# A change to a kernel

A Trainium2 kernel in Tile for eight cores. Each change is traced through the code before it is run; then its result is given, and at the end why.

## The inputs

From the reference program:

~~~python
D_MODEL = 1024
BATCH = 1
SEQ = 256
DEPTH = 2
HEAD_DIM = 64
N_HEADS = D_MODEL // HEAD_DIM
H_FOX = N_HEADS // 4
H_DSA = N_HEADS // 4
H_DIL = N_HEADS // 4
H_MOBA = N_HEADS - H_FOX - H_DSA - H_DIL
IDX_HEADS = 8
IDX_DIM = 32
DSA_TOPK = 256
DIL_PATTERNS = ((128, 1), (512, 4), (2048, 16))
MOBA_BLOCK = 256
MOBA_TOPK = 3
Q_BLOCK = 128
MOBA_Q_BLOCK = 64
D_FF = 4 * D_MODEL
ROPE_THETA = 10000.0
LN_EPS = 1e-5
DEEPNORM_ALPHA = (2.0 * DEPTH) ** 0.25
DEEPNORM_BETA = (8.0 * DEPTH) ** -0.25
ATTN_SCALE = HEAD_DIM ** -0.5
SPLIT_SIZES = (
    H_FOX * HEAD_DIM, H_FOX * HEAD_DIM, H_FOX * HEAD_DIM, H_FOX,
    H_DSA * HEAD_DIM, H_DSA * HEAD_DIM, H_DSA * HEAD_DIM,
    IDX_HEADS * IDX_DIM, IDX_DIM, IDX_HEADS,
    H_DIL * HEAD_DIM, H_DIL * HEAD_DIM, H_DIL * HEAD_DIM,
    H_MOBA * HEAD_DIM, H_MOBA * HEAD_DIM, H_MOBA * HEAD_DIM,
)
D_IN = sum(SPLIT_SIZES)
kernel_name = "hymba_style_fox_dsa_dilated_moba_trunk"
F32 = jnp.float32
def setup_float32(seed: int = 0) -> dict:
    key = jax.random.key(0)
    ks = jax.random.split(key, 11)
    nrm = jax.random.normal
    x = nrm(ks[0], (BATCH, SEQ, D_MODEL), F32)
    w_in = nrm(ks[1], (DEPTH, D_MODEL, D_IN), F32) * D_MODEL ** -0.5
    b_f = 3.0 + 0.5 * nrm(ks[2], (DEPTH, H_FOX), F32)
    w_o = nrm(ks[3], (DEPTH, D_MODEL, D_MODEL), F32) * (D_MODEL ** -0.5 * DEEPNORM_BETA)
    ln1_g = 1.0 + 0.02 * nrm(ks[4], (DEPTH, D_MODEL), F32)
    ln1_b = 0.02 * nrm(ks[5], (DEPTH, D_MODEL), F32)
    w_up = nrm(ks[6], (DEPTH, D_MODEL, D_FF), F32) * D_MODEL ** -0.5
    w_down = nrm(ks[7], (DEPTH, D_FF, D_MODEL), F32) * (D_FF ** -0.5 * DEEPNORM_BETA)
    ln2_g = 1.0 + 0.02 * nrm(ks[8], (DEPTH, D_MODEL), F32)
    ln2_b = 0.02 * nrm(ks[9], (DEPTH, D_MODEL), F32)
    return {"x": x, "w_in": w_in, "b_f": b_f, "w_o": w_o, "ln1_g": ln1_g, "ln1_b": ln1_b,
            "w_up": w_up, "w_down": w_down, "ln2_g": ln2_g, "ln2_b": ln2_b}
def setup_float32(seed=0):
    import zlib
    import numpy as np
    out = dict(_drawn_inputs(seed))
    spreads = {}
    factors = {'b_f': 27.544}
    for name, (base, spread) in spreads.items():
        noise = np.random.default_rng([zlib.crc32(name.encode()), seed]).standard_normal(out[name].shape)
        drawn = base * np.exp(spread * noise) if base else spread * noise
        out[name] = __import__('jax').numpy.asarray(drawn.astype(out[name].dtype))
    for name, factor in factors.items():
        out[name] = (out[name] * factor).astype(out[name].dtype)
    return out
def setup_inputs():
    return {k: jnp.asarray(v).astype(jnp.bfloat16) for k, v in setup_float32(0).items()}
~~~

## The kernel

This version passes the check below.

~~~python
import math
import numpy as np
import ml_dtypes
import concourse.bass as bass
from concourse import mybir
ALL = ("core_a", "core_b", "hbm")
G = [list(range(8))]
BF = mybir.dt.bfloat16
F32 = mybir.dt.float32
ACT = mybir.ActivationFunctionType
ALU = mybir.AluOpType
AX = mybir.AxisListType
NEG = -1.0e30
EPS = 1e-5
ALPHA = 4.0 ** 0.25
T = 256
D = 1024
EARLY = ["IDENT", "REPL", "SELL", "MASKH", "KCS", "SELM"]
EARLY_COLS = [128, 128, 32, 16, 256, 256]
LATE = ["COS", "SIN", "PERM"]
LATE_COLS = [256, 256, 128]
BIAS = ["CAUS", "DHI", "DLO"]
BIAS_COLS = [256, 256, 256]
FP = ["CMASK", "SELF"]
FP_COLS = [128, 128]
OWN = ["COSI", "SINI"]
OWN_COLS = [32, 32]
def _place(names, cols, which):
    out, off = {}, 0
    for n, c in zip(names, cols):
        out[n] = (which, off, off + c)
        off += c
    return out, off
P_EARLY, N_EARLY = _place(EARLY, EARLY_COLS, 0)
P_LATE, N_LATE = _place(LATE, LATE_COLS, 1)
P_FP, N_FP = _place(FP, FP_COLS, 2)
P_OWN, N_OWN = _place(OWN, OWN_COLS, 3)
P_BIAS, N_BIAS = _place(BIAS, BIAS_COLS, 4)
PLACE = {**P_EARLY, **P_LATE, **P_FP, **P_OWN, **P_BIAS}
def input_shard_spec():
    return {
        "w_up": (None, None, ALL),
        "w_down": (None, ALL, None),
    }
def _tables():
    arrs = [np.zeros((8, 128, n), np.float64) for n in (N_EARLY, N_LATE, N_FP, N_OWN, N_BIAS)]
    t = np.arange(T)
    p = np.arange(128)
    inv64 = 10000.0 ** (-np.arange(32) / 32.0)
    inv32 = 10000.0 ** (-np.arange(16) / 16.0)
    for r in range(8):
        kind = r // 2
        def b(n, rows=slice(None)):
            which, lo_, hi_ = PLACE[n]
            return arrs[which][r, rows, lo_:hi_]
        if kind == 0:
            b("COS")[:] = 1.0
        else:
            ang = inv64[p % 32][:, None] * t[None, :]
            b("COS")[:] = np.cos(ang)
            b("SIN")[:] = np.sin(ang) * np.where((p % 64) < 32, 1.0, -1.0)[:, None]
        q, k = (32 * r + p % 32)[:, None], t[None, :]
        causal = k <= q
        cnt = (causal & (q - k <= 128)) * 1 + (causal & ((q - k) % 4 == 0)) + (causal & ((q - k) % 16 == 0))
        dil = np.where(cnt > 0, np.log(np.maximum(cnt, 1)), NEG)
        hi = dil.astype(ml_dtypes.bfloat16).astype(np.float64)
        b("DHI")[:] = hi
        b("DLO")[:] = np.where(dil > -1, dil - hi, 0.0)
        b("CAUS")[:] = np.where(causal, 0.0, NEG)
        b("PERM")[p, (p // 64) * 64 + (p % 64 + 32) % 64] = 1.0
        b("IDENT")[p, p] = 1.0
        b("REPL")[p % 32, p] = 1.0
        b("SELL")[p, p % 32] = 1.0
        for g in range(2):
            b("MASKH")[p, g * 8 + 4 * g + p // 32] = 1.0
        for c in range(2):
            b("SELM")[32 * c + p % 32, 128 * c + p] = 1.0
        e = np.arange(32)
        angk = inv32[e % 16][:, None] * t[None, :]
        b("KCS", slice(0, 32))[:] = np.cos(angk)
        b("KCS", slice(32, 64))[:] = np.sin(angk) * np.where(e < 16, -1.0, 1.0)[:, None]
        rows = np.arange(64)
        kk = (rows // 32)[:, None] * 128 + np.arange(128)[None, :]
        qq = 32 * r + (rows % 32)[:, None]
        b("CMASK", slice(0, 64))[:] = np.where(kk <= qq, -kk * 1e-30, NEG)
        own = 32 * r + np.arange(32)
        ango = own[:, None] * inv32[e % 16][None, :]
        b("COSI", slice(0, 32))[:] = np.cos(ango)
        b("SINI", slice(0, 32))[:] = np.sin(ango) * np.where(e < 16, -1.0, 1.0)[None, :]
        for h in range(4):
            b("SELF")[64 + h, 32 * h:32 * h + 32] = 1.0
    return arrs[0].astype(ml_dtypes.bfloat16), arrs[1].astype(ml_dtypes.bfloat16), \
        arrs[2].astype(np.float32), arrs[3].astype(np.float32), arrs[4].astype(ml_dtypes.bfloat16)
def kernel(tc, ins, outs):
    nc = tc.nc
    tabs = [nc.inline_tensor(a, name=f"tab{i}") for i, a in enumerate(_tables())]
    pid = nc.partition_id()
    x_d = ins["x"].rearrange("a t d -> (a t) d")
    w_in, w_o, w_up, w_dn = ins["w_in"], ins["w_o"], ins["w_up"], ins["w_down"]
    kind = pid // 2
    par = pid % 2
    off_q = kind * 768 + ((kind + 3) // 4) * 4 + (kind // 2) * 296 + par * 128
    with tc.sbuf_pool(name="w", bufs=1) as wp, tc.sbuf_pool(name="act", bufs=1) as ap, \
            tc.sbuf_pool(name="one", bufs=1) as one, tc.psum_pool(name="ps", bufs=7) as pp, \
            tc.psum_pool(name="warm", bufs=1) as pw, \
            tc.manual_schedule(engines={mybir.EngineType.PE, mybir.EngineType.SP, mybir.EngineType.DVE, mybir.EngineType.Activation}):
        def ps(dt=F32):
            return pp.tile([128, 512 if dt == F32 else 1024], dt, tag="ps", name="ps")
        def after(dma, inst):
            if inst is not None:
                tc.add_manual_dep(dma.ins, inst.ins.name,
                                  mybir.DependencyInfo(mybir.DependencyClass.Sync, mybir.DependencyReason.DATA),
                                  reason="load window")
        W = [{}, {}]
        def load_qkv(l, nms, gate=None):
            wl = w_in[l].rearrange("(o p) c -> p o c", p=128)
            for nm in nms:
                W[l][nm] = wp.tile([128, 8, 128], BF, name=f"w{nm}{l}")
                after(nc.sync.dma_start(out=W[l][nm][:], in_=wl[:, :, bass.ds(off_q + "qkv".index(nm) * 256, 128)]), gate)
        def load_proj(l, gate=None):
            d = W[l]
            wl = w_in[l].rearrange("(o p) c -> p o c", p=128)
            d["idx"] = wp.tile([128, 8, 296], BF, name=f"widx{l}")
            d["kif"] = wp.tile([128, 8, 68], BF, name=f"wkif{l}")
            after(nc.sync.dma_start(out=d["idx"][:], in_=wl[:, :, 1540:1836]), gate)
            d["fa"] = wp.tile([128, 8, 4], BF, name=f"wfa{l}")
            if l == 1:
                nc.sync.dma_start(out=d["fa"][:], in_=wl[:, :, 768:772])
            nc.gpsimd.tensor_copy(d["kif"][:, :, 0:32], d["idx"][:, :, 256:288])
            nc.gpsimd.tensor_copy(d["kif"][:, :, 32:48], d["idx"][:, :, 272:288])
            nc.gpsimd.tensor_copy(d["kif"][:, :, 48:64], d["idx"][:, :, 256:272])
            if l == 1:
                join_fa(1)
        def join_fa(l):
            nc.gpsimd.tensor_copy(W[l]["kif"][:, :, 64:68], W[l]["fa"][:])
        def load_mat(l, nm, src, n, c, pieces, gate=None, part=None):
            if nm not in W[l]:
                W[l][nm] = wp.tile([128, n, c], BF, name=f"w{nm}{l}")
            t = W[l][nm]
            src = src.rearrange("(o p) c -> p o c", p=128)
            step = n // pieces
            for i in part if part is not None else range(pieces):
                sl = slice(i * step, (i + 1) * step)
                after(nc.sync.dma_start(out=t[:, sl, :], in_=src[:, sl, :]), gate)
        xown_r = one.tile([32, D], BF, name="xown_r")
        nc.sync.dma_start(out=xown_r[:], in_=x_d[bass.ds(pid * 32, 32), :])
        tb_s = []
        for nm, n, dt_ in (("ce", N_EARLY, BF), ("cl", N_LATE, BF), ("cf", N_FP, F32), ("ci", N_OWN, F32), ("cb", N_BIAS, BF)):
            tb_s.append(one.tile([128, n], dt_, name=nm))
        def load_tab(eng, i, rows=128):
            eng.dma_start(out=tb_s[i][0:rows, :], in_=tabs[i][bass.ds(pid, 1), 0:rows, :].rearrange("a p c -> (a p) c"))
        nc.vector.memset(tb_s[2][:], 0.0)
        load_tab(nc.scalar, 0)
        load_proj(0)
        xrow = one.tile([128, 2, D], BF, name="xrow")
        nc.sync.dma_start(out=xrow[:, 1, :], in_=x_d[128:256, :])
        load_qkv(0, "k")
        load_tab(nc.sync, 1)
        load_qkv(0, "q")
        load_qkv(0, "v")
        load_tab(nc.sync, 4, 32)
        nc.scalar.dma_start(out=xrow[:, 0, :], in_=x_d[0:128, :])
        load_tab(nc.scalar, 3, 32)
        nc.scalar.dma_start(out=W[0]["fa"][:], in_=w_in[0].rearrange("(o p) c -> p o c", p=128)[:, :, 768:772])
        join_fa(0)
        nc.scalar.preload_act_table_set("natural_log_exp_and_others")
        load_tab(nc.scalar, 2, 68)
        H = slice(64, 68)
        bfb = one.tile([128, 2], BF, name="bfb")
        nc.gpsimd.dma_start(out=bfb[H, :], in_=ins["b_f"].rearrange("l c -> c l"))
        vecs = one.tile([64, 128], BF, name="vecs")
        for i, nm in enumerate(("ln1_g", "ln1_b", "ln2_g", "ln2_b")):
            nc.gpsimd.dma_start(out=vecs[16 * i:16 * i + 16, :], in_=ins[nm].rearrange("l (o p) -> (l o) p", p=128))
        load_mat(0, "o", w_o[0], 8, D, 8, part=(4, 5))
        brow = one.tile([64, 2, 256], BF, name="brow")
        for j in range(2):
            nc.gpsimd.dma_start(out=brow[32 * j:32 * j + 32], in_=ins["ln2_b"][1:2, :].rearrange("l (i j d) -> l j i d", i=2, j=2)[:, j].to_broadcast([32, 2, 256]))
        def C(n, rows=slice(None)):
            which, lo, hi = PLACE[n]
            return tb_s[which][rows, lo:hi]
        R32 = slice(0, 32)
        R64 = slice(0, 64)
        ident = C("IDENT")
        onesr = one.tile([128, T], F32, name="onesr")
        nc.vector.memset(onesr[:], 1.0)
        fr = one.tile([128, T], F32, name="fr")
        fl = one.tile([128, T], F32, name="fl")
        fs = one.tile([128, T], F32, name="fs")
        nc.gpsimd.memset(fs[:], 0.0)
        tri = one.tile([128, T], F32, name="tri")
        nc.gpsimd.affine_select(out=tri[:], in_=onesr[:], pattern=[[1, T]], compare_op=ALU.is_ge, fill=0.0,
                                base=0, channel_multiplier=-1)
        qs = []
        for l in range(2):
            qs_l = one.tile([128, 8, 2, 32], BF, name=f"qs{l}")
            nc.gpsimd.memset(qs_l[:], 0.0)
            qs.append(qs_l)
        onesd = one.tile([128, 128], BF, name="onesd")
        nc.gpsimd.memset(onesd[:], 1.0 / D)
        aid = one.tile([128, 128], BF, name="aid")
        nc.gpsimd.tensor_scalar(aid[:], ident, ALPHA, None, ALU.mult)
        filler = one.tile([128, 512], BF, name="filler")
        nc.vector.memset(filler[:], 0.0)
        def warm(n, cols=512):
            wt = pw.tile([128, 512], F32, tag="warm", name="wt")
            mms = [nc.tensor.matmul(wt[:, 0:cols], filler[:, 0:128], filler[:, 0:cols], start=True, stop=True) for _ in range(n)]
            return mms[-1]
        warm(9)
        xo = []
        for i in range(2):
            tp = ps(BF)
            for o in range(4):
                oo = 4 * i + o
                nc.tensor.transpose(tp[:, 32 * o:32 * o + 32], xown_r[:, 128 * oo:128 * oo + 128], ident[0:32, 0:32])
            xo_i = one.tile([128, 4, 32], BF, name=f"xo_in{i}")
            nc.vector.tensor_copy(xo_i[:].rearrange("p o t -> p (o t)"), tp[:, 0:128])
            xo.append(xo_i)
        xT = []
        for i in range(2):
            xT_i = one.tile([128, 8, 4, 32], BF, name=f"xT_in{i}")
            xT.append(xT_i)
        def transpose_x(s):
            for i in range(2):
                tp = ps(BF)
                for o in range(4):
                    oo = 4 * i + o
                    nc.tensor.transpose(tp[:, 128 * o:128 * o + 128], xrow[:, s, 128 * oo:128 * oo + 128], ident)
                dst = xT[i][:, 4 * s:4 * s + 4, :, :].rearrange("p r o t -> p o r t")
                src = tp[:, 0:512].rearrange("p (o r t) -> p o r t", o=4, r=4)
                (nc.vector.tensor_copy if i == 0 else nc.scalar.copy)(dst, src)
        gb = one.tile([128, 4, 2, 8], F32, name="gb")
        gbb = one.tile([128, 2, 8], BF, name="gbb")
        bff = one.tile([128, 2], F32, name="bff")
        nbff = one.tile([128, 2], F32, name="nbff")
        def prep_vectors():
            gbp = ps(BF)
            nc.tensor.transpose(gbp[:, 0:64], vecs[:], ident[0:64, 0:64])
            nc.vector.tensor_copy(gb[:].rearrange("p a l o -> p (a l o)"), gbp[:, 0:64])
            nc.gpsimd.tensor_copy(gbb[:], gb[:, 1])
        stream = [0]
        def exchange(dst, src, **kw):
            stream[0] += 1
            with tc.collective(replica_groups=G, shared_outs=[dst[:]], sems=1, stream=f"s{stream[0]}") as cc:
                (recv,) = cc.sems
                inc = cc.remote_dma_broadcast_einops(dst[:], src[:], remote_sem=recv, **kw)
                cc.wait_inc(recv, inc, acquire=[dst[:]])
        def gather_x(halves, nm):
            out = []
            for i in range(2):
                full = one.tile([128, 8, 4, 32], BF, name=f"{nm}{i}")
                exchange(full, halves[i], repeat="R p o t -> S p R o t")
                out.append(full)
            return out
        def flat(t):
            return t[:].rearrange("p o t -> p (o t)")
        def layer_norm(parts, l, which, nm):
            z = ap.tile([128, 8, 32], BF, name="z")
            sq = ap.tile([128, 8, 32], BF, name="sq")
            for i, (bank, lo, hi) in enumerate(parts):
                src = bank[:, 0:32 * (hi - lo)].rearrange("p (o t) -> p o t", t=32)
                if i == 0:
                    nc.vector.tensor_copy(z[:, lo:hi], src)
                    nc.vector.tensor_tensor(sq[:, lo:hi], z[:, lo:hi], z[:, lo:hi], ALU.mult)
                else:
                    nc.scalar.copy(z[:, lo:hi], src)
                    nc.scalar.activation(sq[:, lo:hi], src, ACT.Square)
            st, st2 = ps(), ps()
            if which == 0:
                warm(1)
            for o in range(8):
                nc.tensor.matmul(st[:, 0:32], onesd[:], z[:, o, :], start=(o == 0), stop=(o == 7))
            for o in range(8):
                mm = nc.tensor.matmul(st2[:, 0:32], onesd[:], sq[:, o, :], start=(o == 0), stop=(o == 7))
            sh = [128, 4, 32]
            ms = ap.tile([128, 32], F32, name="ms")
            m2 = ap.tile([128, 32], F32, name="m2")
            nc.scalar.activation(m2[:], st[:, 0:32], ACT.Square)
            nc.scalar.copy(ms[:], st[:, 0:32])
            var = ap.tile([128, 32], F32, name="var")
            lv = ap.tile([128, 32], F32, name="lv")
            rs = ap.tile([128, 32], F32, name="rs")
            zc, zg, xn, full = [], [], [], []
            fold = which == 0
            last = which == 1 and l == 1
            for i in range(2):
                zc.append(ap.tile(sh, F32, name=f"zc{i}"))
                zg.append(ap.tile(sh, BF if last else F32, name=f"zg{i}"))
                xn.append(one.tile(sh, BF, name=f"{nm}{i}"))
            def center(eng, i):
                eng.tensor_tensor(zc[i][:], z[:, 4 * i:4 * i + 4], ms[:].unsqueeze(1).to_broadcast(sh), ALU.subtract)
            def gain(eng, i):
                gi = gb[:, 2 * which, l, 4 * i:4 * i + 4]
                eng.tensor_tensor(zg[i][:], zc[i][:], gi.unsqueeze(2).to_broadcast(sh), ALU.mult)
            def shift(eng, dst, src, i):
                bi = gb[:, 2 * which + 1, l, 4 * i:4 * i + 4]
                eng.tensor_tensor(dst[:], src[:], bi.unsqueeze(2).to_broadcast(sh), ALU.add)
            center(nc.gpsimd, 1)
            gain(nc.gpsimd, 1)
            nc.vector.scalar_tensor_tensor(var[:], st2[:, 0:32], EPS, m2[:], ALU.add, ALU.subtract)
            center(nc.vector, 0)
            nc.scalar.activation(lv[:], var[:], ACT.Ln)
            gain(nc.vector, 0)
            if last:
                nc.scalar.activation(rs[:], lv[:], ACT.Exp, scale=-0.5)
                rsT = ap.tile([64, 32], F32, name="rsT")
                nc.vector.transpose(rsT[:], rs[R64, :])
                warm(4)
                return zg, rsT
            nc.scalar.activation(rs[:], lv[:], ACT.Exp, scale=-0.5)
            rb_ = rs[:].unsqueeze(1).to_broadcast(sh)
            if fold:
                for i in range(2):
                    nc.vector.tensor_tensor(xn[i][:], zg[i][:], rb_, ALU.mult)
                for i in range(2):
                    full.append(one.tile(sh, BF, name=f"{nm}b{i}"))
                    shift(nc.gpsimd, full[i], xn[i], i)
            else:
                zr = [ap.tile(sh, F32, name=f"zr{i}") for i in range(2)]
                for i in range(2):
                    nc.vector.tensor_tensor(zr[i][:], zg[i][:], rb_, ALU.mult)
                    shift(nc.vector, xn[i], zr[i], i)
            warm(6)
            return xn, full
        o_gate = None
        for l in range(2):
            w = W[l]
            ip, wip = ps(), ps()
            for o in range(8):
                mm = nc.tensor.matmul(ip[0:32, 0:256], xo[o // 4][:, o % 4, :],
                                      w["idx"][:, o, 0:256], start=(o == 0), stop=(o == 7))
                nc.tensor.matmul(wip[0:32, 0:8], xo[o // 4][:, o % 4, :], w["idx"][:, o, 288:296], start=(o == 0), stop=(o == 7))
                fmm = mm if o == 0 else fmm
            if l == 1:
                load_mat(1, "o", w_o[1], 8, D, 8, gate=fmm, part=(4, 5, 6, 7, 0))
                warm(1)
            wi = ap.tile([32, 8], BF, name="wi")
            nc.scalar.copy(wi[:], wip[0:32, 0:8])
            s3 = [32, 8, 32]
            s4 = [32, 8, 2, 16]
            ra = ap.tile(s3, F32, name="ra")
            rb = ap.tile(s4, F32, name="rb")
            qi3 = ip[0:32, 0:256].rearrange("p (h e) -> p h e", h=8)
            qi4 = ip[0:32, 0:256].rearrange("p (h g e) -> p h g e", h=8, g=2)
            if l == 0:
                transpose_x(0)
                transpose_x(1)
            nc.vector.tensor_tensor(ra[:], qi3, C("COSI", R32).unsqueeze(1).to_broadcast(s3), ALU.mult)
            sn = C("SINI", R32).rearrange("p (g e) -> p g e", g=2)
            nc.vector.tensor_tensor(rb[:], qi4[:, :, ::-1, :], sn.unsqueeze(1).to_broadcast(s4), ALU.mult)
            wp_ = ps()
            nc.tensor.matmul(wp_[:, 0:8], C("REPL", R32), wi[:], start=True, stop=True)
            wm = ap.tile([128, 2, 8], F32, name="wm")
            nc.vector.tensor_tensor(wm[:], C("MASKH").rearrange("p (g h) -> p g h", g=2),
                                    wp_[:, 0:8].unsqueeze(1).to_broadcast([128, 2, 8]), ALU.mult)
            qir = ap.tile(s3, BF, name="qir")
            nc.vector.tensor_tensor(qir[:], ra[:], rb[:].rearrange("p h g e -> p h (g e)"), ALU.add)
            wc = ap.tile([128, 2], F32, name="wc")
            nc.vector.tensor_reduce(wc[:], wm[:], AX.X, ALU.add)
            qiT = ap.tile([64, 256], BF, name="qiT")
            nc.vector.transpose(qiT[0:32, :], qir[:].rearrange("p h e -> p (h e)"))
            nc.scalar.copy(qiT[32:64, :], qiT[0:32, :])
            def project(nm, out, part=range(8)):
                mms = [nc.tensor.matmul(out, w[nm][:, o, :], xT[o // 4][:, :, o % 4, :], start=(o == 0), stop=(o == 7)) for o in part]
                return mms[len(mms) // 2]
            kp = ps()
            project("kif", kp[0:68, 0:256])
            kk = ap.tile([64, 256], BF, name="kk")
            nc.vector.tensor_tensor(kk[:], kp[R64, 0:256], C("KCS", R64), ALU.mult)
            Lw = ap.tile([128, 2, 32], BF, name="Lw")
            for g in range(2):
                nc.vector.tensor_scalar(Lw[:, g, :], C("SELL"), wc[:, g:g + 1], None, ALU.mult)
            fn = ap.tile([128, 256], F32, name="fn")
            def rope(nm):
                p_ = ps()
                a1 = ap.tile([128, 256], BF, name=nm + "a1")
                a2 = ap.tile([128, 256], BF, name=nm + "a2")
                def proj(part):
                    project(nm, p_[:, 0:256], part)
                def cos():
                    nc.vector.tensor_tensor(a1[:], p_[:, 0:256], C("COS"), ALU.mult)
                def sin():
                    nc.vector.tensor_tensor(a2[:], p_[:, 0:256], C("SIN"), ALU.mult)
                pb = ap.tile([128, 256], BF, name=nm + "pb")
                def copy():
                    nc.scalar.copy(pb[:], p_[:, 0:256])
                def cos_copy():
                    nc.vector.tensor_tensor(a1[:], pb[:], C("COS"), ALU.mult)
                def sin_copy():
                    nc.vector.tensor_tensor(a2[:], pb[:], C("SIN"), ALU.mult)
                def join():
                    r_ = ps()
                    nc.tensor.matmul(r_[:, 0:256], ident, a1[:], start=True, stop=False)
                    nc.tensor.matmul(r_[:, 0:256], C("PERM"), a2[:], start=False, stop=True)
                    return r_
                return (proj, cos, sin, join) if nm == "k" else (proj, copy, cos_copy, sin_copy, join)
            kown = one.tile([128, 256], BF, name=f"kown{l}")
            kall = one.tile([128, 8, 256], BF, name=f"kall{l}")
            qall = one.tile([128, 8, 2, 32], BF, name=f"qall{l}")
            vown = one.tile([128, 2, 128], BF, name=f"vown{l}")
            vall = one.tile([128, 8, 2, 128], BF, name=f"vall{l}")
            def send_k(rk):
                nc.scalar.copy(kown[:], rk[:, 0:256])
                exchange(kall, kown, repeat="R p k -> S p R k")
            def send_q(rq):
                for j in range(2):
                    hs = slice(64 * j, 64 * j + 64)
                    nc.scalar.mul(qs[l][hs, :, j, :], rq[hs, 0:256].rearrange("p (r t) -> p r t", r=8), 0.125)
                exchange(qall, qs[l], rearrange="R p S j t -> S p R j t")
            vT = ap.tile([128, 256], BF, name="vT")
            def project_v():
                vp = ps()
                return vp, project("v", vp[:, 0:256])
            def send_v(vp):
                nc.scalar.copy(vT[:], vp[:, 0:256])
                vtp = ps(BF)
                for c in range(2):
                    mm = nc.tensor.transpose(vtp[:, 128 * c:128 * c + 128], vT[:, 128 * c:128 * c + 128], ident)
                nc.scalar.copy(vown[:].rearrange("p s e -> p (s e)"), vtp[:, 0:256])
                exchange(vall, vown, repeat="R p c e -> S p R c e")
                return mm
            rel = ap.tile([128, 2, 256], BF, name="rel")
            isps = [ps(), ps()]
            def index_scores():
                for g in range(2):
                    nc.tensor.matmul(isps[g][:, 0:256], qiT[:, 128 * g:128 * g + 128], kk[:], start=True, stop=True)
            def index_relu():
                nc.scalar.activation(rel[:, 0, :], isps[0][:, 0:256], ACT.Relu)
                nc.vector.tensor_scalar(rel[:, 1, :], isps[1][:, 0:256], 0.0, None, ALU.max)
            fe = ap.tile([128, 256], F32, name="fe")
            lfe = ap.tile([128, 2, 128], F32, name="lfe")
            def forget_gate():
                if l == 0:
                    nc.scalar.copy(bff[H, :], bfb[H, :])
                    nc.scalar.mul(nbff[H, :], bfb[H, :], -1.0)
                nc.scalar.activation(fn[H, :], kp[H, 0:256], ACT.Abs, bias=bff[H, l:l + 1])
                nc.scalar.activation(fr[H, :], kp[H, 0:256], ACT.Relu, bias=nbff[H, l:l + 1], scale=-1.0)
            def forget():
                nc.scalar.activation(fe[H, :], fn[H, :], ACT.Exp, scale=-1.0)
                nc.scalar.activation(fl[H, :], fe[H, :], ACT.Ln, bias=1.0)
                nc.gpsimd.tensor_tensor(fs[H, :], fr[H, :], fl[H, :], ALU.add)
            def forget_rows():
                lp = ps()
                for c in range(2):
                    mm = nc.tensor.matmul(lp[:, 128 * c:128 * c + 128], fs[:, 128 * c:128 * c + 128], C("SELF"), start=True, stop=True)
                nc.scalar.copy(lfe[:].rearrange("p c q -> p (c q)"), lp[:, 0:256])
                return mm
            sc = ap.tile([64, 128], F32, name="sc")
            scp = ps()
            def index_sum_mm():
                for c in range(2):
                    for g in range(2):
                        nc.tensor.matmul(scp[32 * c:32 * c + 32, 0:128], Lw[:, g, :], rel[:, g, 128 * c:128 * c + 128],
                                         start=(g == 0), stop=(g == 1))
            def index_sum_add():
                nc.vector.tensor_tensor(sc[:], scp[0:64, 0:128], C("CMASK", R64), ALU.add)
            def index_sum():
                index_sum_mm()
                index_sum_add()
            top = ap.tile([64, 64], F32, name="top")
            wk = ap.tile([64, 128], F32, name="wk")
            def top_max(i):
                nc.vector.max(top[:, 8 * i:8 * i + 8], (sc if i == 0 else wk)[:])
            def top_drop(i):
                nc.vector.match_replace(wk[:], top[:, 8 * i:8 * i + 8], (sc if i == 0 else wk)[:], -3.0e38)
            def top_rounds(lo, hi):
                for i in range(lo, hi):
                    top_max(i)
                    top_drop(i)
            msk = ap.tile([64, 128], BF, name="msk")
            def threshold(steps):
                tb = ap.tile([64, 64], F32, name="tb")
                nc.vector.tensor_copy(tb[0:32, :], top[32:64, ::-1])
                steps[0]()
                nc.vector.tensor_copy(tb[32:64, :], top[0:32, ::-1])
                steps[1]()
                tm = ap.tile([64, 64], F32, name="tm")
                nc.vector.tensor_tensor(tm[:], top[:], tb[:], ALU.max)
                steps[2]()
                thr = ap.tile([64, 1], F32, name="thr")
                nc.vector.tensor_reduce(thr[:], tm[:], AX.X, ALU.min)
                nc.vector.tensor_scalar(msk[:], sc[:], thr[:, 0:1], NEG, ALU.is_lt, ALU.mult)
                steps[3]()
            S = {}
            def biases():
                for kd in (2, 3, 1, 0):
                    bank = ps()
                    S[kd] = bank[:, 0:256]
                    nc.tensor.matmul(S[kd], C("REPL", R32), C("DHI" if kd == 2 else "CAUS", R32), start=True, stop=False, skip_group_check=True)
                    if kd == 2:
                        nc.tensor.matmul(S[kd], C("REPL", R32), C("DLO", R32), start=False, stop=False, skip_group_check=True)
            lo4, hi4 = range(4), range(4, 8)
            kproj, kcos, ksin, kjoin = rope("k")
            qproj, qcopy, qcos, qsin, qjoin = rope("q")
            if l == 0:
                kproj(lo4)
                index_scores()
                index_relu()
                kproj(hi4)
                index_sum_mm()
                kcos()
                index_sum_add()
                ksin()
                forget_gate()
                forget()
                qproj(lo4)
                rk = kjoin()
                qproj(hi4)
                send_k(rk)
                qcopy()
                top_max(0)
                top_drop(0)
                top_max(1)
                top_drop(1)
                qcos()
                top_max(2)
                qsin()
                top_drop(2)
                vp, pmm = project_v()
                send_q(qjoin())
                fmm = forget_rows()
                biases()
                vmm = send_v(vp)
                top_rounds(3, 6)
                prep_vectors()
            else:
                kproj(range(6))
                index_scores()
                index_relu()
                kproj(range(6, 8))
                qproj(range(2))
                index_sum_mm()
                kcos()
                index_sum_add()
                ksin()
                forget_gate()
                forget()
                qproj(range(2, 6))
                rk = kjoin()
                qproj(range(6, 8))
                send_k(rk)
                qcopy()
                top_max(0)
                top_drop(0)
                top_max(1)
                top_drop(1)
                qcos()
                top_max(2)
                qsin()
                top_drop(2)
                vp, pmm = project_v()
                send_q(qjoin())
                fmm = forget_rows()
                biases()
                vmm = send_v(vp)
                top_rounds(3, 5)
            if l == 0:
                load_mat(0, "o", w_o[0], 8, D, 8, gate=pmm, part=(6,))
                load_mat(0, "o", w_o[0], 8, D, 8, gate=fmm, part=(7,))
                load_mat(0, "o", w_o[0], 8, D, 8, gate=vmm, part=(0, 1, 2, 3))
            for kd in (2, 3, 0, 1):
                if kd == 0:
                    nc.tensor.matmul(S[0], lfe[:, 0, :], tri[:], start=False, stop=False, skip_group_check=True)
                    nc.tensor.matmul(S[0][:, 128:256], lfe[:, 1, :], tri[:, 0:128], start=False, stop=False, skip_group_check=True)
                for i in range(2):
                    r = 2 * kd + i
                    mm = nc.tensor.matmul(S[kd][64 * i:64 * i + 64, :], qall[:, r].rearrange("p j t -> p (j t)"), kall[:, r, :],
                                          start=False, stop=(kd != 1), skip_group_check=True)
                    if kd == 2 and i == 0:
                        smm = mm
            if l == 1:
                load_mat(1, "o", w_o[1], 8, D, 8, gate=smm, part=(1, 2, 3))
            load_mat(l, "up", w_up[l], 8, 512, 2, gate=smm)
            load_mat(l, "dn", w_dn[l], 4, D, 4, gate=smm, part=(0,))
            warm(2 + l)
            nms, pes, sms, ris, pns, pTs, tps = {}, {}, {}, {}, {}, {}, {}
            for kd in range(4):
                nms[kd] = ap.tile([128, 1], F32, name=f"nm{kd}")
                pes[kd] = ap.tile([128, 256], BF, name=f"pe{kd}")
                sms[kd] = ap.tile([128, 1], F32, name=f"sm{kd}")
                ris[kd] = ap.tile([128, 1], F32, name=f"ri{kd}")
                pns[kd] = ap.tile([128, 256], BF, name=f"pn{kd}")
                pTs[kd] = ap.tile([128, 2, 128], BF, name=f"pT{kd}")
            def row_max(kd):
                nc.vector.tensor_reduce(nms[kd][:], S[kd], AX.X, ALU.max, negate=True)
                nc.scalar.activation(pes[kd][:], S[kd], ACT.Exp, bias=nms[kd][:], accum_out=sms[kd][:])
            def invert(kd):
                nc.vector.reciprocal(ris[kd][:], sms[kd][:])
            def normalize(kd):
                nc.vector.tensor_scalar(pns[kd][:], pes[kd][:], ris[kd][:], None, ALU.mult)
            def transpose_p(kd):
                tps[kd] = ps(BF)
                for c in range(2):
                    nc.tensor.transpose(tps[kd][:, 128 * c:128 * c + 128], pns[kd][:, 128 * c:128 * c + 128], ident)
            def evac_p(kd):
                copy = nc.vector.tensor_copy if kd < 2 else nc.scalar.copy
                copy(pTs[kd][:].rearrange("p c q -> p (c q)"), tps[kd][:, 0:256])
            def values(kd, out, first):
                for i in range(2):
                    for j in range(2):
                        hs = slice(64 * j, 64 * j + 64)
                        for c in range(2):
                            nc.tensor.matmul(out[hs, 32 * (first + i):32 * (first + i) + 32], vall[:, 2 * kd + i, c, hs],
                                             pTs[kd][:, c, 32 * (2 * i + j):32 * (2 * i + j) + 32],
                                             start=(c == 0), stop=(c == 1), skip_group_check=True)
            oT = ap.tile([128, 8, 32], BF, name="oT")
            def mask_scores():
                for c in range(2):
                    nc.tensor.matmul(S[1][:, 128 * c:128 * c + 128], C("SELM", R64)[:, 128 * c:128 * c + 128], msk[:],
                                     start=False, stop=(c == 1), skip_group_check=True)
            if l == 1:
                top_rounds(5, 6)
            top_max(6)
            if l == 0:
                top_drop(6)
                row_max(2)
                top_max(7)
                row_max(3)
            else:
                row_max(2)
                top_drop(6)
                row_max(3)
                top_max(7)
            invert(2)
            op2, op3 = ps(), ps()
            def after_merge():
                invert(3)
                normalize(2)
            threshold([lambda: None, lambda: None, after_merge, lambda: None])
            transpose_p(2)
            evac_p(2)
            row_max(0)
            normalize(3)
            mask_scores()
            values(2, op2, 0)
            transpose_p(3)
            row_max(1)
            evac_p(3)
            nc.vector.tensor_copy(oT[:, 0:2].rearrange("p r t -> p (r t)"), op2[:, 0:64])
            invert(0)
            normalize(0)
            banks = [ps(), ps()]
            for i in range(2):
                nc.tensor.matmul(banks[i][:, 0:128], aid[:], flat(xo[i]), start=True, stop=False, skip_group_check=True)
            warm(1, 256)
            def out_proj(i, slots):
                for s, r in slots:
                    for o in range(4):
                        oo = 4 * i + o
                        nc.tensor.matmul(banks[i][:, 32 * o:32 * o + 32], w["o"][:, r, 128 * oo:128 * oo + 128], oT[:, s, :],
                                         start=False, stop=(s == 7), skip_group_check=True)
            slots = ((0, 4), (1, 5), (2, 6), (3, 7), (4, 0), (5, 1))
            out_proj(0, slots[:2])
            pns[1] = pes[1]
            transpose_p(1)
            transpose_p(0)
            nc.vector.reciprocal(ris[1][:], sms[1][:])
            evac_p(1)
            evac_p(0)
            out_proj(1, slots[:2])
            values(3, op3, 0)
            nc.vector.tensor_copy(oT[:, 2:4].rearrange("p r t -> p (r t)"), op3[:, 0:64])
            dg = ap.tile([128, 128], F32, name="dg")
            nc.scalar.activation(dg[:], ident, ACT.Copy, scale=ris[1][:])
            rbp = ps()
            dv = dg[:].rearrange("p (i j q) -> p i j q", i=2, j=2)
            for j in range(2):
                nc.tensor.matmul(rbp[64 * j:64 * j + 64, 0:64], onesr[:, 0:64], dv[:, :, j, :], start=True, stop=True)
            rb1 = ap.tile([128, 64], F32, name="rb1")
            nc.scalar.copy(rb1[:], rbp[:, 0:64])
            opd = ps()
            values(1, opd, 0)
            op0 = ps()
            values(0, op0, 0)
            nc.scalar.copy(oT[:, 4:6].rearrange("p r t -> p (r t)"), op0[:, 0:64])
            nc.vector.tensor_tensor(oT[:, 6:8].rearrange("p r t -> p (r t)"), opd[:, 0:64], rb1[:], ALU.mult)
            for i in range(2):
                out_proj(i, slots[2:4])
            for i in range(2):
                out_proj(i, slots[4:])
            for i in range(2):
                out_proj(i, ((6, 2), (7, 3)))
            xs1, xo1 = layer_norm([(banks[0], 0, 4), (banks[1], 4, 8)], l, 0, f"xo1_{l}")
            cp = ps()
            for ft in range(4):
                for o in range(8):
                    nc.tensor.matmul(cp[:, ft:ft + 1], w["up"][:, o, 128 * ft:128 * ft + 128], gbb[:, l, o:o + 1],
                                     start=(o == 0), stop=(o == 7), skip_group_check=True)
            cu = ap.tile([128, 4], F32, name="cu")
            x1T = gather_x(xs1, f"x1T{l}")
            nc.scalar.copy(cu[:], cp[:, 0:4])
            wm_ = warm(2)
            load_mat(l, "dn", w_dn[l], 4, D, 4, gate=wm_, part=(1, 2, 3))
            if l == 1:
                bcol = one.tile([64, 2, 256], BF, name="bcol")
                nc.vector.tensor_copy(bcol[:], brow[:])
            if l == 0:
                load_proj(1)
                load_qkv(1, "k")
            hT = one.tile([128, 4, 256], BF, name=f"hT{l}")
            ups = [ps() for _ in range(4)]
            for i in range(2):
                for ft in range(4):
                    for o in range(4):
                        mm = nc.tensor.matmul(ups[ft][:, 0:256], w["up"][:, 4 * i + o, 128 * ft:128 * ft + 128], x1T[i][:, :, o, :],
                                              start=(i == 0 and o == 0), stop=(i == 1 and o == 3))
            for ft in range(4):
                rl = ap.tile([128, 256], F32, name="rl", bufs=2)
                nc.scalar.activation(rl[:], ups[ft][:, 0:256], ACT.Relu, bias=cu[:, ft:ft + 1])
                nc.vector.scalar_tensor_tensor(hT[:, ft, :], ups[ft][:, 0:256], cu[:, ft:ft + 1], rl[:], ALU.add, ALU.mult)
            yR = []
            pieces = ((0, 4), (4, 6), (6, 8))
            for lo, hi in pieces:
                n = hi - lo
                yS = one.tile([128, 8, n, 32], BF, name=f"yS{lo}{l}")
                dps = [ps() for _ in range(n)]
                for fp in range(2):
                    for j in range(n):
                        o = lo + j
                        for ft in (2 * fp, 2 * fp + 1):
                            mm = nc.tensor.matmul(dps[j][:, 0:256], w["dn"][:, ft, 128 * o:128 * o + 128], hT[:, ft, :],
                                             start=(ft == 0), stop=(ft == 3))
                for j in range(n):
                    dst = yS[:, :, j, :]
                    src = dps[j][:, 0:256].rearrange("p (s t) -> p s t", s=8)
                    if j % 2 == 1:
                        nc.scalar.copy(dst, src)
                    else:
                        nc.vector.tensor_copy(dst, src)
                yR_h = one.tile([128, 8, n, 32], BF, name=f"yR{lo}{l}")
                exchange(yR_h, yS, rearrange="R p S o t -> S p R o t")
                yR.append(yR_h)
            banks = [ps() for _ in pieces]
            for i, (lo, hi) in enumerate(pieces):
                xr = xo1[lo // 4][:, lo % 4:lo % 4 + hi - lo]
                nc.tensor.matmul(banks[i][:, 0:32 * (hi - lo)], aid[:], xr.rearrange("p o t -> p (o t)"), start=True, stop=False)
            for i, (lo, hi) in enumerate(pieces):
                if i != 1:
                    wm_ = warm(2)
                    if l == 0 and i == 0:
                        load_qkv(1, "qv", gate=wm_)
                for r in range(8):
                    nc.tensor.matmul(banks[i][:, 0:32 * (hi - lo)], ident, yR[i][:, r].rearrange("p o t -> p (o t)"), start=False, stop=(r == 7))
            xo, mm = layer_norm([(banks[i], lo, hi) for i, (lo, hi) in enumerate(pieces)], l, 1, f"xo2_{l}")
            if l == 0:
                xT = gather_x(xo, "xT1_")
        tpf, fins = [], []
        for i in range(2):
            tp = ps(BF)
            for o in range(4):
                j = o // 2
                nc.tensor.transpose(tp[32 * j:32 * j + 32, 128 * (o % 2):128 * (o % 2) + 128], xo[i][:, o, :], ident)
            tpf.append(tp)
            fin = one.tile([64, 256], BF, name=f"fin{i}")
            nc.vector.scalar_tensor_tensor(fin[:], tpf[i][0:64, 0:256], mm[:, 0:1], bcol[:, i, :], ALU.mult, ALU.add)
            fins.append(fin)
        dst = outs[0].rearrange("a (r t) (i j d) -> i j t (a r) d", t=32, i=2, j=2)
        for i in range(2):
            fin = fins[i]
            fall = one.tile([64, 8, 256], BF, name=f"fall{i}")
            exchange(fall, fin, repeat="R p d -> S p R d")
            for j in range(2):
                eng = nc.sync if j == 0 else nc.scalar
                eng.dma_start(out=dst[i, j], in_=fall[32 * j:32 * j + 32])
~~~

## The check

Each version is built for the chip and then run in the instruction-level simulator with its race detector on. The run must end, and the outputs must be finite and agree with the reference within bounds. A version can fail by a data race, a semaphore race, a deadlock, NaN or inf, wrong values, a read of memory that it has not written, or a refusal by the build. The simulator fills memory that was never written with NaN and refuses most reads of bytes that still belong to an earlier tile. Tile gives a tile its slot at its first write; tiles of one tag take their slots in the order in which the code first writes them, while other ready work may be reordered; a deadlock over slots is found when the kernel is built.

## Change 1, to the kernel above

~~~diff
--- before.py
+++ after.py
@@ -17,8 +17,8 @@
 D = 1024
 EARLY = ["IDENT", "REPL", "SELL", "MASKH", "KCS", "SELM"]
 EARLY_COLS = [128, 128, 32, 16, 256, 256]
-LATE = ["COS", "SIN", "PERM"]
-LATE_COLS = [256, 256, 128]
+LATE = ["COS", "SIN", "PERM", "KCSO"]
+LATE_COLS = [256, 256, 128, 32]
 BIAS = ["CAUS", "DHI", "DLO"]
 BIAS_COLS = [256, 256, 256]
 FP = ["CMASK", "SELF"]
@@ -84,9 +84,11 @@
         qq = 32 * r + (rows % 32)[:, None]
         b("CMASK", slice(0, 64))[:] = np.where(kk <= qq, -kk * 1e-30, NEG)
         own = 32 * r + np.arange(32)
+        b("KCSO", slice(0, 64))[:] = b("KCS", slice(0, 64))[:, own]
         ango = own[:, None] * inv32[e % 16][None, :]
-        b("COSI", slice(0, 32))[:] = np.cos(ango)
-        b("SINI", slice(0, 32))[:] = np.sin(ango) * np.where(e < 16, -1.0, 1.0)[None, :]
+        for h in range(2):
+            b("COSI", slice(32 * h, 32 * h + 32))[:] = np.cos(ango)
+            b("SINI", slice(32 * h, 32 * h + 32))[:] = np.sin(ango) * np.where(e < 16, -1.0, 1.0)[None, :]
         for h in range(4):
             b("SELF")[64 + h, 32 * h:32 * h + 32] = 1.0
     return arrs[0].astype(ml_dtypes.bfloat16), arrs[1].astype(ml_dtypes.bfloat16), \
@@ -160,7 +162,7 @@
         load_qkv(0, "v")
         load_tab(nc.sync, 4, 32)
         nc.scalar.dma_start(out=xrow[:, 0, :], in_=x_d[0:128, :])
-        load_tab(nc.scalar, 3, 32)
+        load_tab(nc.scalar, 3, 64)
         nc.scalar.dma_start(out=W[0]["fa"][:], in_=w_in[0].rearrange("(o p) c -> p o c", p=128)[:, :, 768:772])
         join_fa(0)
         nc.scalar.preload_act_table_set("natural_log_exp_and_others")
@@ -325,57 +327,83 @@
         for l in range(2):
             w = W[l]
             ip, wip = ps(), ps()
-            for o in range(8):
-                mm = nc.tensor.matmul(ip[0:32, 0:256], xo[o // 4][:, o % 4, :],
-                                      w["idx"][:, o, 0:256], start=(o == 0), stop=(o == 7))
-                nc.tensor.matmul(wip[0:32, 0:8], xo[o // 4][:, o % 4, :], w["idx"][:, o, 288:296], start=(o == 0), stop=(o == 7))
-                fmm = mm if o == 0 else fmm
-            if l == 1:
-                load_mat(1, "o", w_o[1], 8, D, 8, gate=fmm, part=(4, 5, 6, 7, 0))
+            P = 32 * (l + 1)
+            kkx = None
+            if l == 0:
+                for o in range(8):
+                    nc.tensor.matmul(ip[0:32, 0:256], xo[o // 4][:, o % 4, :], w["idx"][:, o, 0:256], start=(o == 0), stop=(o == 7))
+                    nc.tensor.matmul(wip[0:32, 0:8], xo[o // 4][:, o % 4, :], w["idx"][:, o, 288:296], start=(o == 0), stop=(o == 7))
+            else:
+                kio = ps()
+                kko = one.tile([68, 64], BF, name="kko")
+                kkx = one.tile([68, 8, 64], BF, name="kkx")
+                nc.gpsimd.memset(kko[:], 0.0)
+                for h in range(2):
+                    for o in range(4 * h, 4 * h + 4):
+                        xo_o = xo[h][:, o % 4, :]
+                        nc.tensor.matmul(kio[0:68, 0:32], w["kif"][:, o, :], xo_o, start=(o == 0), stop=(o == 7))
+                    for o in range(4 * h, 4 * h + 4):
+                        for c in range(2):
+                            nc.tensor.matmul(ip[32 * c:32 * c + 32, 0:256], xo[h][:, o % 4, :], w["idx"][:, o, 0:256],
+                                             start=(o == 0), stop=(o == 7), skip_group_check=True)
+                nc.vector.tensor_tensor(kko[0:64, 0:32], kio[0:64, 0:32], C("KCSO", R64), ALU.mult)
+                nc.scalar.copy(kko[H, :].bitcast(F32), kio[H, 0:32])
+                exchange(kkx, kko, repeat="R p t -> S p R t")
+                for o in range(8):
+                    nc.tensor.matmul(wip[0:32, 0:8], xo[o // 4][:, o % 4, :], w["idx"][:, o, 288:296], start=(o == 0), stop=(o == 7))
                 warm(1)
             wi = ap.tile([32, 8], BF, name="wi")
             nc.scalar.copy(wi[:], wip[0:32, 0:8])
-            s3 = [32, 8, 32]
-            s4 = [32, 8, 2, 16]
-            ra = ap.tile(s3, F32, name="ra")
-            rb = ap.tile(s4, F32, name="rb")
-            qi3 = ip[0:32, 0:256].rearrange("p (h e) -> p h e", h=8)
-            qi4 = ip[0:32, 0:256].rearrange("p (h g e) -> p h g e", h=8, g=2)
+            s3 = [P, 8, 32]
+            s4 = [P, 8, 2, 16]
+            ra = ap.tile([64, 8, 32], F32, name="ra")[0:P]
+            rb = ap.tile([64, 8, 2, 16], F32, name="rb")[0:P]
+            qi3 = ip[0:P, 0:256].rearrange("p (h e) -> p h e", h=8)
+            qi4 = ip[0:P, 0:256].rearrange("p (h g e) -> p h g e", h=8, g=2)
             if l == 0:
                 transpose_x(0)
                 transpose_x(1)
-            nc.vector.tensor_tensor(ra[:], qi3, C("COSI", R32).unsqueeze(1).to_broadcast(s3), ALU.mult)
-            sn = C("SINI", R32).rearrange("p (g e) -> p g e", g=2)
-            nc.vector.tensor_tensor(rb[:], qi4[:, :, ::-1, :], sn.unsqueeze(1).to_broadcast(s4), ALU.mult)
+            nc.vector.tensor_tensor(ra, qi3, C("COSI", slice(0, P)).unsqueeze(1).to_broadcast(s3), ALU.mult)
+            sn = C("SINI", slice(0, P)).rearrange("p (g e) -> p g e", g=2)
+            nc.vector.tensor_tensor(rb, qi4[:, :, ::-1, :], sn.unsqueeze(1).to_broadcast(s4), ALU.mult)
             wp_ = ps()
             nc.tensor.matmul(wp_[:, 0:8], C("REPL", R32), wi[:], start=True, stop=True)
             wm = ap.tile([128, 2, 8], F32, name="wm")
             nc.vector.tensor_tensor(wm[:], C("MASKH").rearrange("p (g h) -> p g h", g=2),
                                     wp_[:, 0:8].unsqueeze(1).to_broadcast([128, 2, 8]), ALU.mult)
-            qir = ap.tile(s3, BF, name="qir")
-            nc.vector.tensor_tensor(qir[:], ra[:], rb[:].rearrange("p h g e -> p h (g e)"), ALU.add)
+            qir = ap.tile([64, 8, 32], BF, name="qir")[0:P]
+            nc.vector.tensor_tensor(qir, ra, rb.rearrange("p h g e -> p h (g e)"), ALU.add)
             wc = ap.tile([128, 2], F32, name="wc")
             nc.vector.tensor_reduce(wc[:], wm[:], AX.X, ALU.add)
             qiT = ap.tile([64, 256], BF, name="qiT")
-            nc.vector.transpose(qiT[0:32, :], qir[:].rearrange("p h e -> p (h e)"))
-            nc.scalar.copy(qiT[32:64, :], qiT[0:32, :])
+            nc.vector.transpose(qiT[0:P, :], qir.rearrange("p h e -> p (h e)"))
+            if l == 0:
+                nc.scalar.copy(qiT[32:64, :], qiT[0:32, :])
             def project(nm, out, part=range(8)):
                 mms = [nc.tensor.matmul(out, w[nm][:, o, :], xT[o // 4][:, :, o % 4, :], start=(o == 0), stop=(o == 7)) for o in part]
                 return mms[len(mms) // 2]
-            kp = ps()
-            project("kif", kp[0:68, 0:256])
-            kk = ap.tile([64, 256], BF, name="kk")
-            nc.vector.tensor_tensor(kk[:], kp[R64, 0:256], C("KCS", R64), ALU.mult)
+            if l == 0:
+                kp = ps()
+                project("kif", kp[0:68, 0:256])
+                kk_t = ap.tile([64, 256], BF, name="kk")
+                nc.vector.tensor_tensor(kk_t[:], kp[R64, 0:256], C("KCS", R64), ALU.mult)
+                kk, zf = kk_t[:], kp[H, 0:256]
+            else:
+                kk = kkx[R64, :, 0:32]
+                zf = kkx[H].bitcast(F32)
             Lw = ap.tile([128, 2, 32], BF, name="Lw")
             for g in range(2):
-                nc.vector.tensor_scalar(Lw[:, g, :], C("SELL"), wc[:, g:g + 1], None, ALU.mult)
+                if l == 0:
+                    nc.vector.tensor_scalar(Lw[:, g, :], C("SELL"), wc[:, g:g + 1], None, ALU.mult)
+                else:
+                    nc.scalar.activation(Lw[:, g, :], C("SELL"), ACT.Copy, scale=wc[:, g:g + 1])
             fn = ap.tile([128, 256], F32, name="fn")
             def rope(nm):
                 p_ = ps()
                 a1 = ap.tile([128, 256], BF, name=nm + "a1")
                 a2 = ap.tile([128, 256], BF, name=nm + "a2")
                 def proj(part):
-                    project(nm, p_[:, 0:256], part)
+                    return project(nm, p_[:, 0:256], part)
                 def cos():
                     nc.vector.tensor_tensor(a1[:], p_[:, 0:256], C("COS"), ALU.mult)
                 def sin():
@@ -422,7 +450,7 @@
             isps = [ps(), ps()]
             def index_scores():
                 for g in range(2):
-                    nc.tensor.matmul(isps[g][:, 0:256], qiT[:, 128 * g:128 * g + 128], kk[:], start=True, stop=True)
+                    nc.tensor.matmul(isps[g][:, 0:256], qiT[:, 128 * g:128 * g + 128], kk, start=True, stop=True)
             def index_relu():
                 nc.scalar.activation(rel[:, 0, :], isps[0][:, 0:256], ACT.Relu)
                 nc.vector.tensor_scalar(rel[:, 1, :], isps[1][:, 0:256], 0.0, None, ALU.max)
@@ -432,8 +460,9 @@
                 if l == 0:
                     nc.scalar.copy(bff[H, :], bfb[H, :])
                     nc.scalar.mul(nbff[H, :], bfb[H, :], -1.0)
-                nc.scalar.activation(fn[H, :], kp[H, 0:256], ACT.Abs, bias=bff[H, l:l + 1])
-                nc.scalar.activation(fr[H, :], kp[H, 0:256], ACT.Relu, bias=nbff[H, l:l + 1], scale=-1.0)
+                d3 = (lambda t: t[H, :].rearrange("p (r t) -> p r t", r=8)) if l else (lambda t: t[H, :])
+                nc.scalar.activation(d3(fn), zf, ACT.Abs, bias=bff[H, l:l + 1])
+                nc.scalar.activation(d3(fr), zf, ACT.Relu, bias=nbff[H, l:l + 1], scale=-1.0)
             def forget():
                 nc.scalar.activation(fe[H, :], fn[H, :], ACT.Exp, scale=-1.0)
                 nc.scalar.activation(fl[H, :], fe[H, :], ACT.Ln, bias=1.0)
@@ -523,21 +552,21 @@
                 top_rounds(3, 6)
                 prep_vectors()
             else:
-                kproj(range(6))
+                lm = kproj(lo4)
+                load_mat(1, "o", w_o[1], 8, D, 8, gate=lm, part=(4, 5, 6, 7))
+                kproj(hi4)
                 index_scores()
+                kcos()
                 index_relu()
-                kproj(range(6, 8))
-                qproj(range(2))
+                qproj(lo4)
                 index_sum_mm()
-                kcos()
+                ksin()
                 index_sum_add()
-                ksin()
+                rk = kjoin()
+                qproj(hi4)
+                send_k(rk)
                 forget_gate()
                 forget()
-                qproj(range(2, 6))
-                rk = kjoin()
-                qproj(range(6, 8))
-                send_k(rk)
                 qcopy()
                 top_max(0)
                 top_drop(0)
@@ -568,7 +597,7 @@
                     if kd == 2 and i == 0:
                         smm = mm
             if l == 1:
-                load_mat(1, "o", w_o[1], 8, D, 8, gate=smm, part=(1, 2, 3))
+                load_mat(1, "o", w_o[1], 8, D, 8, gate=smm, part=(0, 1, 2, 3))
             load_mat(l, "up", w_up[l], 8, 512, 2, gate=smm)
             load_mat(l, "dn", w_dn[l], 4, D, 4, gate=smm, part=(0,))
             warm(2 + l)
~~~

### Trace

1. Hunks in the diff's order.
   - `LATE` gains `KCSO` (32 columns of table 1); `_tables` fills it and writes `COSI`/`SINI` on 64 rows.
   - `load_tab(nc.scalar, 3, 64)` loads 64 rows of `ci` instead of 32.
   - In layer 1 the index projection is split: new PSUM tile `kio`, new SBUF tiles `kko` [68,64] and `kkx` [68,8,64], one more exchange, and `ip` written on 64 partitions.
   - `ra`, `rb`, `qir` and `qiT` work on P = 32 or 64 rows.
   - Layer 1 drops `kp` and takes `kk` and `zf` from `kkx`; `Lw` moves to ScalarE there; `proj` returns an instruction.
   - `forget_gate` reads `zf` and writes `fn` and `fr` through `d3`; the layer 1 order changes; `w["o"]` parts are regrouped as (4,5,6,7) and (0,1,2,3).

2. Tables. `_place` gives `KCSO` columns 640 to 672, so `N_LATE` is 672, and `cl` is sized by `N_LATE`. `b("KCS", slice(0, 64))[:, own]` is 64 x 32, and the KCS lines stand above it, so it copies filled values. `load_tab(nc.sync, 1)` brings all 128 rows. For `COSI` in layer 1, rows 32 to 63 are read; `for h in range(2)` fills them and the 64-row load writes them in SBUF. Every byte has a writer under its name.

3. The `kio` matmuls. For h=0, o runs 0 to 3; for h=1, 4 to 7. `start` is true at o=0 and `stop` at o=7, so one group of eight writes `kio[0:68, 0:32]`. The stationary operand is `w["kif"][:, o, :]`, 128 x 68, and the moving operand 128 x 32. Is `kif` complete for layer 1? `load_proj(1)` runs in layer 0, copies columns 0 to 64, and `join_fa(1)` fills 64 to 68. It is.

4. The `ip` groups. Two groups are open in one bank, c=0 on partitions 0-31 and c=1 on 32-63, both with a start at o=0. Does the second start wipe the first's bits? The Trainium skill's PSUM page says a first matmul clears bits over the bank on the quadrants it writes, so groups in different quadrants are independent. The `kio` group interleaves in another bank. Both quadrants receive the same product. Closed.

5. `kko`. The GpSimd memset covers 68 x 64. VectorE then writes rows 0-63, columns 0-31, from `kio[0:64]` times `KCSO`: one PSUM input, one SBUF. ScalarE writes `kko[H, :].bitcast(F32)`: 64 bf16 are 128 bytes, or 32 fp32, matching `kio[H, 0:32]`. Columns 32-63 of rows 0-63 keep zeros, so the broadcast reads no unwritten byte. Tile orders the memset before the two other writers, since each overlaps it in the same tile.

6. The exchange. `repeat="R p t -> S p R t"` gives `kkx[p, R, t]` = rank R's `kko[p, t]`; shapes are [68,8,64] and [68,64]. `cc.wait_inc(..., acquire=[dst[:]])` orders the readers. `kkx` sits in pool `one` under its own name, written once, so no earlier tile's bytes are overwritten remotely. A fresh stream name and one receive semaphore are taken: 3 + 2 + 3 exchanges per layer, plus 2 and 2, make 20; this makes 21. The 68 partitions are no multiple of 16. The DMA page allows an ordinary DMA fewer engines, with the increment still reaching 16, and 68 divides by 4; whether the broadcast follows that rule is not on the page.

7. Does the broadcast carry fp32 halves as bf16 in rows 64-67? A low half may look like a bf16 NaN. The bytes are copied without a cast, and the only reader is `kkx[H].bitcast(F32)`; `index_scores` takes rows 0-63 only. No arithmetic sees the halves. Whether a finite check looks at a DMA's elements is not on the page, so this stays as a residue.

8. Values of `kk`. Key index is 32R + t in `kkx[R64, :, 0:32]`, the same order as `xT[..][:, :, o, :]` with R ahead of t. `KCSO` for rank R uses columns 32R + t. First key: R=0, t=0; middle: R=4, t=0 gives 128; last: R=7, t=31 gives 255. The moving operand [64,8,32] counts 256, as do the outputs. Rounding to bf16 comes after the same product as in layer 0.

9. `qiT`. With P=64 the transposition is [64,256] to [64,256]. Does it turn 32 x 32 blocks in place? The skill's VectorE page says blocks of 32 x 32 are transposed independently. Partitions 32-63 of `qir` repeat 0-31, so `qiT[32:64]` repeats `qiT[0:32]`, which is what the ScalarE copy made. In layer 0 the copy remains.

10. `Lw` and the gate. ScalarE computes Copy with a `[128,1]` fp32 pointer scale, SBUF to SBUF, legal, and the product is the same. `d3(fn)` is [4,8,32] and so is `zf`; the flat key order is 32r + t. Input and output both start at partition 64. Layer 0 keeps `kp[H, 0:256]`.

11. PSUM slots in layer 1, in first-write order: kio, ip, wip, wp_, k's p_, isps[0], isps[1], q's p_, scp, rk, vp, rq, lp, four S, vtp. Seven slots. The eighth tile, q's p_, needs one free: `kio` is freed by the `kko` multiply and copy, both early. For `scp`, `rk`, vp and rq four more are free in time: ip's after `rb`, wip's after `wi`, wp_'s after `wm`, k's p_ after `ksin`. Each release stands before the need on in-order queues. No cycle.

12. Queue orders. VectorE: kcos, relu, ksin, sum add. PE: kproj, scores, qproj lo4, sum, join, qproj hi4. `index_sum_mm` needs `rel` and `Lw`, produced earlier; `kjoin` needs `ksin`, whose inputs are ready. ScalarE: relu, the `kown` copy, then the gate, whose input came with `kkx` before the scores. The gate on `lm` waits for a kproj matmul that needs only `xT` and the k weights, so SP does not wait on a later load.

13. `w["o"]` in layer 1: parts 4-7, then 0-3, eight slices once each, each loaded before the `out_proj` matmuls that read it by tile dependencies. The removed block held only loads, and its gate `fmm` is reassigned by `forget_rows`.

14. Weighing. No certain fault appears. The riskiest new access is the mixed bf16/fp32 reading of `kkx`, closed by `zf = kkx[H].bitcast(F32)` over bytes that `kko[H, :].bitcast(F32)` wrote in full. What remains is the 68-row broadcast and any finite check on its raw halves. The forecast is a pass.

Verdict before the run: it passes the check (chance of passing: 74 in 100).

### Result

The version produced NaN or inf.

~~~text
concourse.bass_interp.WorkerFailure: Worker process crashed during simulation: 1 (exit code 1), 6 (exit code 1)
Worker 1 raised bass_rust.NonfiniteError: kko_978 has 1 nan elements, 0.022977941176470586%
(The other workers' errors are in this exception's `raised`, and on stderr.)
~~~

## Trying a fix

Step 7 names it: fp32 gate halves under a bf16 type. `kko` counts 68 x 64 = 4352 elements, and 1/4352 is the printed 0.022978%; worker 1 met one such half. A repair must send rows 64-67 typed fp32; one fp32 payload of equal bytes does.

~~~diff
--- before.py
+++ after.py
@@ -336,7 +336,6 @@
             else:
                 kio = ps()
-                kko = one.tile([68, 64], BF, name="kko")
-                kkx = one.tile([68, 8, 64], BF, name="kkx")
-                nc.gpsimd.memset(kko[:], 0.0)
+                kko = one.tile([68, 32], F32, name="kko")
+                kkx = one.tile([68, 8, 32], F32, name="kkx")
                 for h in range(2):
                     for o in range(4 * h, 4 * h + 4):
@@ -347,6 +346,6 @@
                             nc.tensor.matmul(ip[32 * c:32 * c + 32, 0:256], xo[h][:, o % 4, :], w["idx"][:, o, 0:256],
                                              start=(o == 0), stop=(o == 7), skip_group_check=True)
-                nc.vector.tensor_tensor(kko[0:64, 0:32], kio[0:64, 0:32], C("KCSO", R64), ALU.mult)
-                nc.scalar.copy(kko[H, :].bitcast(F32), kio[H, 0:32])
+                nc.vector.tensor_tensor(kko[0:64, :], kio[0:64, 0:32], C("KCSO", R64), ALU.mult)
+                nc.scalar.copy(kko[H, :], kio[H, 0:32])
                 exchange(kkx, kko, repeat="R p t -> S p R t")
                 for o in range(8):
@@ -390,6 +389,7 @@
                 kk, zf = kk_t[:], kp[H, 0:256]
             else:
-                kk = kkx[R64, :, 0:32]
-                zf = kkx[H].bitcast(F32)
+                kk_t = ap.tile([64, 256], BF, name="kk")
+                nc.scalar.copy(kk_t[:].rearrange("p (r t) -> p r t", r=8), kkx[R64])
+                kk, zf = kk_t[:], kkx[H]
             Lw = ap.tile([128, 2, 32], BF, name="Lw")
             for g in range(2):
~~~

All 68 x 32 elements are now written and sent as genuine fp32, so no half is judged alone. `kkx` keeps its 1024 bytes per partition, and `kk` reuses its layer 0 slot. The new ScalarE cast rounds the same product to bf16; it waits for the exchange, which every core feeds from earlier work, so no cycle arises. A later race or wrong value that the stop hid remains the main risk. Chance of passing: 77 in 100.

The patched version passed the check.

The run confirms that with `kko` and `kkx` fp32 the finite check passes and nothing behind it fails; no run was made on a chip. The patch quiets the check: rounding moves behind the exchange, results stay the same. "A repair must send rows 64-67 typed fp32" is too strong; finite bf16 parts would also do. `Lw` on ScalarE now queues behind a cast that waits for the exchange; it could precede the cast.

## Why change 1 failed

The check lists NaN or inf as a failure, and the message counts elements by the type of the view that is read, here the exchange's `src[:]`, which is bf16. The low 16 bits of an fp32 word are a bf16 NaN when bits 7 to 14 are all ones and bits 0 to 6 not all zero, about 1 in 258. Before the change the gate read `kp[H, 0:256]` straight from fp32 PSUM.

On a chip the copy moves these bytes uncast and only the fp32 view is computed on, so only the checker objects.

The trace in hindsight. Step 7 asked the right question and left it open: "Whether a finite check looks at a DMA's elements is not on the page, so this stays as a residue." It leaned on "No arithmetic sees the halves", although the check lists NaN or inf as a failure of its own, beside wrong values. Its "the only reader is `kkx[H].bitcast(F32)`" also leaves out the exchange, which takes `src[:]`, all of `kko` under its declared bf16 type. The printed shapes allowed a count: `kko[H, :].bitcast(F32)` has 4 x 32 = 128 words per core and 1024 over eight cores. If the low halves are spread evenly, about four of them are NaN patterns, so a failure was nearly certain. Step 14 then ranked the line as closed by `zf = kkx[H].bitcast(F32)`, which settles only the gate's reader.

Step 6's count holds. The kernel before the change has 3 + 2 + 3 exchanges per layer, 2 for `xT1_` and 2 for `fall`, that is 16 + 2 + 2 = 20, so 21 is right. The patched version keeps that exchange, its 68 partitions and the layer 1 order of the change, and passed.

To carry over. When a tile declared bf16 carries fp32 words through a bitcast, count the words: the low halves are arbitrary bit patterns, and this simulator's finite check can refuse them where a read takes them through a bf16 view, as the exchange's `src[:]` did.
